# A change to a kernel

A Trainium2 kernel in raw Bass. Each change is traced through the code before it is run; then its result is given, and at the end why.

## The inputs

From the reference program:

~~~python
D_MODEL = 1024
BATCH = 1
SEQ = 512
DEPTH = 2
CTX_LEN = 256
GRID_W = 64
N_MIXERS = 3
EPS = 1e-6
ROPE_THETA = 10000.0
GLA_HEADS = 4
GLA_DK = D_MODEL // 2 // GLA_HEADS
GLA_DV = D_MODEL // GLA_HEADS
GLA_GATE_RANK = 16
GLA_TAU = 16.0
GLA_CHUNK = 64
DIFF_HD = 64
DIFF_HEADS = D_MODEL // (2 * DIFF_HD)
DIFF_QBLOCK = 128
SSD_DINNER = 2 * D_MODEL
SSD_HEADDIM = 64
SSD_HEADS = SSD_DINNER // SSD_HEADDIM
SSD_STATE = 128
SSD_GROUPS = 4
SSD_CONV = 5
SSD_CHUNK = 128
PEER_KEYS = 128
PEER_EXPERTS = PEER_KEYS * PEER_KEYS
PEER_HEADS = 8
PEER_DKEY = 256
PEER_TOPK = 16
PEER_CHUNK = 128
kernel_name = "hybrid_gla_diffattn_ssd_peer_dit"
~~~

The reference program's inputs, by name, type and shape:

~~~text
x: float32 [1, 512, 1024]
c: float32 [1, 1024]
ctx: float32 [1, 256, 1024]
c_ctx: float32 [1024]
norm1_g: float32 [2, 1024]
norm2_g: float32 [2, 1024]
w_mod: float32 [2, 1024, 6144]
b_mod: float32 [2, 6144]
peer_wq: float32 [2, 1024, 2048]
peer_subkeys: float32 [2, 2, 128, 128]
peer_u: float32 [2, 16384, 1024]
peer_v: float32 [2, 16384, 1024]
gla_w_in: float32 [1, 1024, 3104]
gla_w_alpha: float32 [1, 2, 16, 512]
gla_b_alpha: float32 [1, 2, 512]
gla_norm_g: float32 [1, 256]
gla_w_out: float32 [1, 1024, 1024]
diff_w_in: float32 [1, 1024, 3072]
diff_lambda: float32 [1, 4, 64]
diff_norm_g: float32 [1, 128]
diff_w_out: float32 [1, 1024, 1024]
ssd_w_in: float32 [0, 1024, 5184]
ssd_conv_w: float32 [0, 5, 3072]
ssd_conv_b: float32 [0, 3072]
ssd_dt_bias: float32 [0, 2, 32]
ssd_a_log: float32 [0, 2, 32]
ssd_d: float32 [0, 32]
ssd_norm_g: float32 [0, 2048]
ssd_w_out: float32 [0, 2048, 1024]
final_g: float32 [1024]
~~~

## The kernel

This version passes the check below. Parts that the changes do not touch are left out, as marked.

~~~python
import itertools
import math
from contextlib import ExitStack
import numpy as np
import concourse.bass as bass
from concourse import mybir
from concourse.alu_op_type import AluOpType as ALU
F32 = mybir.dt.float32
F32R = mybir.dt.float32r
U32 = mybir.dt.uint32
ACT = mybir.ActivationFunctionType
AX = mybir.AxisListType
ds = bass.ds
P = 128
D = 1024
C = D // P
NCTX = 256
NLAT = 512
T = NCTX + NLAT
# ... lines 20 to 23 left out
GLA_DV = D // GLA_HEADS
GLA_RANK = 16
GLA_TAU = 16.0
LEVELS = 7
TO_START, TO_END = LEVELS, LEVELS + 1
CHUNKS = T // P
CTX_CHUNKS = NCTX // P
FORWARD = list(range(CHUNKS))
BACKWARD = list(range(CTX_CHUNKS))[::-1] + list(range(CTX_CHUNKS, CHUNKS))[::-1]
NMASK = 2 * LEVELS + 1
HD = 64
DIFF_HEADS = D // (2 * HD)
GRID_W = 64
LAMBDA_INIT = 0.8 - 0.6 * math.exp(-0.3 * 1)
HEADS = 8
KEYS = 128
TOPK = 16
# ... lines 41 to 47 stand in the diff
MOD_EARLY = 2
GROUP = 2
QUAD = 4
TURN_UNITS = 2 * KEYS // QUAD
TURN_GLA, TURN_OUT = 8, (16, 12)
OUT_SLOTS = 4
TG = 32
MIXER_ARENA = 40288
# ... lines 56 to 62 stand in the diff
    for t in range(P):
        for level in range(LEVELS):
            b = 1 << level
            mid = t // (2 * b) * (2 * b) + b
            if t >= mid:
                m[0, mid:t + 1, level, t] = 1
                m[1, mid:t, level, t] = 1
            else:
                m[0, t + 1:mid, level, t] = 1
                m[1, t:mid, level, t] = 1
        m[0, :t + 1, TO_START, t] = 1
        m[0, t + 1:, TO_END, t] = 1
        m[1, t:, TO_START, t] = 1
        m[1, :t, TO_END, t] = 1
    return m.reshape(2, P, -1)
def gla_masks():
# ... lines 79 to 87 left out
def rope_tables():
    n = HD // 4
    freqs = np.float32(10000.0) ** (-np.arange(n, dtype=np.float32) / np.float32(n))
    rows = NLAT // GRID_W
    row = np.repeat(np.arange(rows), GRID_W).astype(np.float32)
    col = np.tile(np.arange(GRID_W), rows).astype(np.float32)
    angle = np.concatenate([row[:, None] * freqs, col[:, None] * freqs], -1).astype(np.float32)
    angle = np.tile(angle.T, (P // (HD // 2), 1)).astype(np.float64)
# ... lines 96 to 104 left out
class Chain:
    def __init__(self, sem):
        self.sem, self.base, self.n, self.turn = sem, 0, 0, None
    def loop(self, turn, per):
        self.turn, self.per = turn, per
    def inc(self, ins):
        ins.then_inc(self.sem, 1)
        self.n += 1
    def wait(self, engine):
        at = self.base + self.n
        engine.wait_ge(self.sem, at if self.turn is None else self.turn * self.per + at)
# ... lines 116 to 122 left out
def build(nc, a, out):
    ctx = ExitStack()
    with ctx:
        def sem(name):
            return ctx.enter_context(nc.semaphore(name))
        def sb(name, width, dt=F32):
            return ctx.enter_context(nc.sbuf_tensor(name, [P, width], dt))
        B = Names()
        B.a, B.out = a, out
        held, kept, B.used = {}, {}, []
        def stage_sem(name):
            if name not in held:
                held[name] = sem(name)
            B.used.append(held[name])
            return held[name]
        def kept_sem(name):
            if name not in kept:
                kept[name] = sem(name)
            return kept[name]
        B.sem, B.kept = stage_sem, kept_sem
        B.u_in, B.v_in = ([sem(f"peer_{x}_row_in{s}") for s in range(n)] for x, n in (("u", U_SLOTS), ("v", V_SLOTS)))
        B.rows_before = 0
        B.u_rows = [nc.dram_tensor(f"u_rows{layer}", (KEYS * KEYS, D), F32, kind="Internal").ap() for layer in range(DEPTH)]
        B.ps = ctx.enter_context(nc.psum_tensor("ps", [P, 8, 512], F32))
        B.h = sb("hidden", C * T)[:, :].rearrange("p (c t) -> p c t", c=C)
        with nc.sbuf_tensor("mixer_in_parts", [P, C * T], F32R) as whole:
            B.x_r = whole[:, :].rearrange("p (c t) -> p c t", c=C)
        B.x = sb("mixer_in", C * T)[:, :].rearrange("p (c t) -> p c t", c=C)
        B.mod = sb("modulation", DEPTH * 6 * C * 2)[:, :].rearrange("p (l k c s) -> p l k c s", l=DEPTH, k=6, s=2)
        small = sb("small", 4 * C + C + 5 * 2)
        B.gains = small[:, 0:5 * C].rearrange("p (n c) -> p n c", n=5)
        B.mod_bias = sb("mod_bias", DEPTH * 6 * C)[:, :]
        B.cond = sb("cond", 2 * C)[:, :].rearrange("p (c s) -> p c s", s=2)
        B.ident = sb("identity", P)
# ... lines 157 to 165 stand in the diff
        B.part_arena = sb("part_arena", PART_ARENA, F32R)
        B.best = sb("best", BEST)
# ... lines 168 to 173 stand in the diff
            made = stage(B, *args)
            made["used"] = B.used
            return made
        B.start_loads = [(B.h, a["hidden"]), (small[:, 0:5 * C], a["gains"])]
        stages = [make(modulation)]
        for layer, segs in ((0, (CTX, LAT)), (1, (LAT,))):
            project = make(project_out, a["gla_w_out"] if layer == 0 else a["diff_w_out"], segs[0][0], layer, segs)
            mixer = make(gla if layer == 0 else attention, project["ahead"])
            keys = make(product_keys, layer, segs)
            stages += [make(norm, layer, B.gains[:, layer], 0, 1, (CTX, LAT), 0, mixer["ahead"]),
                       mixer, project,
                       make(norm, layer, B.gains[:, 2 + layer], 3, 4, segs, SPARSE_TILES[layer], keys["ahead"]),
                       keys, make(peer, layer, segs)]
        stages += [make(norm, 1, B.gains[:, 4], None, None, (LAT,))]
        seen = set()
        for stage in stages:
            stage["again"] = [s for s in stage["used"] if s.name in seen]
            seen |= {s.name for s in stage["used"]}
        out_written = sem("out_written")
        stage_done, cleared = sem("stage_done"), sem("cleared")
        def run(engine, which):
            def meet():
                engine.drain().then_inc(stage_done, 1)
                meetings.append(1)
# ... lines 198 to 222 left out
            run(dve, "vector")
        @block.scalar
        def _(act):
            run(act, "scalar")
        @block.gpsimd
        def _(pool):
            run(pool, "gpsimd")
class Arena:
    def __init__(self, ap):
        self.ap, self.at = ap, 0
    def take(self, width, dt=None):
        v = self.ap[:, self.at:self.at + width]
        self.at += width
        return v if dt is None else v.bitcast(dt)
class ModTiles:
    def __init__(self, B, arenas, name, first, per, at):
# ... lines 239 to 245 stand in the diff
        sp.dma_start(self.w[slot].rearrange("p m c n -> p m (c n)"),
# ... lines 247 to 253 stand in the diff
                               start=c == 0, stop=c == C - 1)
        mm.then_inc(self.used, 1)
    def add(self, dve, n, tiles):
        at = ds(self.first + n * tiles, tiles)
        dve.tensor_tensor(self.B.mod.rearrange("p l k c s -> p (l k c) s")[:, at, :], self.out[:, 0:tiles, :],
                          self.B.mod_bias[:, at].unsqueeze(2).to_broadcast([P, tiles, 2]), ALU.add).then_inc(self.added, 1)
class ModGroups:
    def __init__(self, B):
        ar = Arena(B.peer_arena)
        ar.at = peer_lots_at(0)
        self.B, self.first = B, 6 * C
        self.w = [ar.take(MOD_GROUP * C * P).rearrange("p (m c n) -> p m c n", m=MOD_GROUP, c=C) for _ in range(3)]
        self.rows = [B.ps[0:2, bank, :] for bank in (0, 1, 6, 7)]
        self.out = B.ps[:, 5, 0:2 * MOD_GROUP * MOD_GROUPS].rearrange("p (m s) -> p m s", s=2)
        self.loaded = [B.sem(f"turn_loaded{s}") for s in range(3)]
        self.multiplied, self.moved, self.turned = (B.sem(x) for x in ("summed", "moved", "turn_turned"))
    def load(self, sp, n):
        sp.dma_start(self.w[n % 3].rearrange("p m c n -> p m (c n)"),
                     self.B.a["w_mod"][ds(self.first + n * MOD_GROUP, MOD_GROUP)].rearrange("m p c n -> p m (c n)")
                     ).then_inc(self.loaded[n % 3], 16)
    def multiply(self, pe, n):
        for c in range(C):
            mm = pe.matmul(self.rows[n % 4], self.B.cond[:, c, :], self.w[n % 3][:, :, c, :], start=c == 0, stop=c == C - 1)
        return mm
class RowTurner:
    def __init__(self, B, first, count, inside, outside):
# ... lines 280 to 282 left out
        self.loaded = [B.sem(f"turn_loaded{s}") for s in range(len(inside))]
        self.stored = [B.sem(f"turn_stored{s}") for s in range(len(outside))]
        self.turned = B.sem("turn_turned")
    def load(self, queue, n):
        s = n % len(self.inside)
        layer, at = divmod(self.first + n, TURN_UNITS)
        quad, half = divmod(at, 2)
        for r in (0, 2, 1, 3):
            queue.dma_start(self.inside[s][32 * r:32 * r + 32, :].rearrange("p (a n) -> p a n", a=4),
                            self.src[layer][QUAD * quad + r, :, 4 * half:4 * half + 4, :].rearrange("(a p) c i -> p a (c i)", a=4)
                            ).then_inc(self.loaded[s], 16)
    def begin(self, queue):
        for n in range(min(self.count, len(self.inside))):
            self.load(queue, n)
# ... lines 297 to 307 left out
    def follow(self, queue, n):
        layer, at = divmod(self.first + n, TURN_UNITS)
# ... lines 310 to 315 left out
        if n + len(self.inside) < self.count:
            self.load(queue, n + len(self.inside))
# ... lines 318 to 321 left out
def modulation(B):
    QUADS = 2 * C // 4
    ar = Arena(B.mixer_arena)
# ... lines 325 to 328 left out
    cond_in, cond_ready, start_in, summed, moved, turned = (
        B.sem(x) for x in ("cond_in", "cond_ready", "start_in", "summed", "moved", "turn_turned"))
    w_in = [B.sem(f"tile_in{n}") for n in range(QUADS)]
    def sync(sp):
        sp.dma_start(raw, B.a["cond"]).then_inc(cond_in, 16)
        sp.dma_start(B.mod_bias, B.a["b_mod"]).then_inc(cond_in, 16)
        for n in range(QUADS):
            at = slice(4 * n, 4 * n + 4)
            sp.dma_start(w[:, at].rearrange("p m c n -> p m (c n)"), B.a["w_mod"][at].rearrange("m p c n -> p m (c n)")
                         ).then_inc(w_in[n], 16)
            if n == 0:
                sp.dma_start(B.ident[:, :], B.a["ident"]).then_inc(cond_in, 16)
        for to, at in B.start_loads:
            sp.dma_start(to, at).then_inc(start_in, 16)
        sp.wait_ge(start_in, 16 * len(B.start_loads))
    def tensor(pe):
# ... lines 345 to 351 left out
        for n in range(QUADS):
            pe.wait_ge(w_in[n], 16)
# ... lines 354 to 365 left out
    def vector(dve):
        dve.wait_ge(cond_in, 48)
        dve.wait_ge(turned, QUADS)
        dve.tensor_tensor(B.mod.rearrange("p l k c s -> p (l k c) s")[:, 0:2 * C, :], out,
                          B.mod_bias[:, 0:2 * C].unsqueeze(2).to_broadcast([P, 2 * C, 2]), ALU.add)
    return {"sync": sync, "tensor": tensor, "scalar": scalar, "vector": vector}
def norm(B, layer, gain, shift, scale, segs, split=0, ahead=None):
    dst = B.x
    ar = Arena(B.peer_arena if split else B.mixer_arena)
# ... lines 375 to 377 left out
    sq = [ar.take(T) for _ in range(2)]
    ms, r, tmp = ar.take(T), ar.take(T), ar.take(T)
    factor = ar.take(C * 2).rearrange("p (c s) -> p c s", s=2)
    used, squared, root, chain_s, scaled, shifted, high, low, row_mm, row_ev = (
        B.sem(x) for x in ("used", "squared", "root", "chain", "scaled", "shifted", "high", "low", "row_mm", "row_ev"))
    rows_at = t0 + n - split * P
    def scalar(act):
        for c in range(C):
            act.wait_ge(used, c + 1)
# ... lines 387 to 389 left out
        if shift is not None:
            for c in range(C):
                act.wait_ge(scaled, c + 1)
                for (s0, m, which) in segs:
                    ins = act.activation(dst[:, c, s0:s0 + m], dst[:, c, s0:s0 + m], ACT.Identity,
                                         bias=B.mod[:, layer, shift, c, which:which + 1])
# ... lines 396 to 399 left out
    def tensor(pe):
        pe.sem_inc(used, 2)
        for c in range(C):
# ... lines 403 to 406 left out
            mm.then_inc(used, 1)
# ... lines 408 to 416 left out
    def vector(dve):
        chain = Chain(chain_s)
        if shift is not None:
            chain.inc(dve.scalar_tensor_tensor(out=factor, in0=B.mod[:, layer, scale], scalar=1.0,
# ... lines 421 to 424 left out
        dve.wait_ge(used, C + 2)
        for (s0, m, which) in segs:
            chain.inc(dve.tensor_scalar(ms[:, s0:s0 + m], B.ps[:, which, 0:m], 1.0 / D, EPS, ALU.mult, ALU.add))
# ... lines 428 to 455 left out
def gla(B, project_ahead):
    H, DV2 = GLA_HEADS, GLA_DV // P
    ar = Arena(B.mixer_arena)
    oT = ar.take(C * T).rearrange("p (c t) -> p c t", c=C)
# ... lines 460 to 462 left out
    lo = ar.take(T)
# ... lines 464 to 466 left out
    q, k = ([ar.take(T) for _ in range(2)] for _ in range(2))
# ... lines 468 to 474 left out
    q_b = ar.take(T)
    s_f = [ar.take(GLA_DV) for _ in range(2)]
    s_b = ar.take(CHUNKS * GLA_DV).rearrange("p (n v) -> p n v", n=CHUNKS)
    o = ar.take(DV2 * T).rearrange("p (v t) -> p v t", v=DV2)
    sq = masked[:, 0:DV2 * T].rearrange("p (v t) -> p v t", v=DV2)
    ms, r, tmp = dec[:, 0:T], dec[:, T:2 * T], masked[:, 0:T]
    ngain = ar.take(DV2)
    LOW = 2 * GLA_RANK + 1
    ps = B.ps
    MOD = 4 * C // H
    BESIDE = [range(MOD * s // CHUNKS, MOD * (s + 1) // CHUNKS) for s in range(CHUNKS)]
    mod = ModTiles(B, (ar, ar), "mod", 2 * C, 1, ps[:, 7, 0:2 * MOD])
    names = ("const_in", "w_in", "wv_in", "lo_mm", "lo_ev", "u_mm", "u_ev", "z_chain", "z_act", "la_ok", "passed",
# ... lines 488 to 490 left out
    (const_in, w_in, wv_in, lo_mm, lo_ev, u_mm, u_ev, z_chain, z_act, la_ok, passed,
     eb_mm, eb_ok, kd_ok, kt_mm, kt_ok, st_mm, st_ok,
     ex_mm, ex_ok, rf_ok, rb_ok, sc_mm, sc_read, pt_ok, fkt_mm, fkt_ok, fst_mm, fst_ok,
     o_mm, o_ev, sq_ok, ms_mm, ms_ok, root_ok, silu_ok, head_ok, dve_chain) = (
        B.kept("gla_" + x) if x in ("const_in", "w_in", "wv_in") else B.sem(x) for x in names)
# ... lines 496 to 517 left out
    turner = RowTurner(B, 0, BEFORE + UNITS_OF_HEAD * H, [rows_in[:, s * 2 * D:s * 2 * D + 2 * D] for s in range(2)],
                       [rows_in[:, 4 * D + s * D:5 * D + s * D] for s in range(2)])
    hidden_in = B.sem("hidden_in")
# ... lines 521 to 525 left out
    def weights(sp, h):
        sp.dma_start(wqkg, B.a["gla_w_qkg"][h]).then_inc(w_in, 16)
# ... lines 528 to 539 left out
    def sync(sp):
        turner.begin(sp)
        for m in range(2):
            mod.load(sp, m, m)
# ... lines 544 to 551 left out
        for h in range(H):
            at = BEFORE + UNITS_OF_HEAD * h
            for s in range(CHUNKS):
                for m in BESIDE[s]:
                    if MOD * h + m + 2 < MOD * H:
                        mod.load(sp, MOD * h + m + 2, m % 2)
# ... lines 558 to 574 left out
    def tensor(pe):
# ... lines 576 to 586 left out
        def unit(h, par, u, pieces=(0, 1)):
# ... lines 588 to 590 left out
            if 0 in pieces:
# ... lines 592 to 595 left out
                if what != Z:
                    pe.wait_ge(wv_in if what == V else w_in, 16 * h + 16)
# ... lines 598 to 609 left out
        def head(h, par, first, last):
# ... lines 611 to 623 left out
            for s in range(CHUNKS):
# ... lines 625 to 638 left out
                for m in BESIDE[s]:
                    mod.multiply(pe, MOD * h + m, m % 2, m)
# ... lines 641 to 648 left out
            pe.wait_ge(mod.added, h + 1)
            for c in FORWARD:
# ... lines 651 to 677 left out
                for n in range(DV2):
                    half = slice(n * P, n * P + P)
                    more = [(v[par][:, c, half], pT)]
                    if c:
                        more.append((s_f[c % 2][:, half], q_f))
                    if c != BACKWARD[0]:
                        more.append((s_b[:, c, half], q_b[:, c * P:c * P + P]))
# ... lines 685 to 692 left out
        pe.sem_inc(mod.used, 2)
# ... lines 694 to 698 left out
    def scalar(act):
        def unit(h, par, u):
# ... lines 701 to 716 left out
            else:
                s0, m, _ = part
                act.sem_inc(passed, 1)
# ... lines 720 to 723 left out
        def silu(h):
            act.wait_ge(u_ev, NP * h + NP)
            act.sem_inc(passed, 1)
# ... lines 727 to 779 left out
    def vector(dve):
# ... lines 781 to 811 left out
        def head(h, par, first, last):
# ... lines 813 to 841 left out
            dve.wait_ge(mod.used, MOD * h + MOD + 2)
            mod.add(dve, h, MOD)
# ... lines 844 to 895 left out
def project_out(B, w_dram, t_first, layer, segs):
    ar = Arena(B.mixer_arena)
    mixed = ar.take(C * T).rearrange("p (c t) -> p c t", c=C)
    w = [ar.take(C * P).rearrange("p (c n) -> p c n", c=C) for _ in range(OUT_SLOTS)]
    w_in = [B.kept(f"out_w_in{s}") for s in range(OUT_SLOTS)]
    w_before = C // OUT_SLOTS * layer
    summed, added = (B.sem(x) for x in ("summed", "added"))
    count = TURN_OUT[layer]
    turner = RowTurner(B, (TURN_GLA + (2 * CHUNKS + 1) * GLA_HEADS, 2 * TURN_UNITS - count)[layer], count, [ar.take(2 * D) for _ in range(4)],
                       [ar.take(D) for _ in range(4)])
    def turns(n):
        return range(count * n // C, count * (n + 1) // C)
    def ahead(sp, n):
        sp.dma_start(w[n % OUT_SLOTS], w_dram[n]).then_inc(w_in[n % OUT_SLOTS], 16)
# ... lines 910 to 918 left out
    def tensor(pe):
        for n in range(C):
            pe.wait_ge(w_in[n % OUT_SLOTS], 16 * (w_before + n // OUT_SLOTS + 1))
# ... lines 922 to 927 left out
    def vector(dve):
        dve.sem_inc(added, 2)
        for n in range(C):
# ... lines 931 to 933 left out
            for (s0, m, which) in segs:
                h = B.h[:, n, s0:s0 + m]
                ins = dve.scalar_tensor_tensor(out=h, in0=B.ps[:, 2 * (n % 2) + which, 0:m],
                                               scalar=B.mod[:, layer, 2, n, which:which + 1], in1=h, op0=ALU.mult, op1=ALU.add)
            ins.then_inc(added, 1)
    return {"ahead": ahead, "sync": sync, "tensor": tensor, "vector": vector}
def attention(B, project_ahead):
    H, QT, KT = DIFF_HEADS, NLAT // P, T // P
    ar = Arena(B.mixer_arena)
    mixed = ar.take(C * T).rearrange("p (c t) -> p c t", c=C)
# ... lines 944 to 946 left out
    q, k = ([ar.take(n) for _ in range(2)] for n in (NLAT, T))
    v = [ar.take(T).rearrange("p (n v) -> p n v", n=KT) for _ in range(2)]
    p = [[ar.take(T) for _ in range(2)] for _ in range(2)]
# ... lines 950 to 953 left out
    ps = B.ps
# ... lines 955 to 957 left out
    (const_in, w_in0, w_in1, u_mm, u_ev, turn_mm, turn_read, cos_chain, qk_ok, s_mm, max_ok,
     exp_ok, p_ok, at_mm, at_ev, o_mm, o_ev, o_used, sq_ok, ms_mm, ms_ok, root_ok,
     lam_a, lam_b, lam_chain, soft_chain, finish_chain) = (
        B.kept("att_" + x) if x in ("const_in", "w_in0", "w_in1") else B.sem(x) for x in names)
    w_in = (w_in0, w_in1)
# ... lines 963 to 969 left out
    turner = RowTurner(B, FIRST_UNIT, 2 * TURN_UNITS - TURN_OUT[1] - FIRST_UNIT, [ar.take(2 * D) for _ in range(2)],
                       [ar.take(D) for _ in range(4)])
# ... lines 972 to 981 left out
    def weights(sp, n):
        sp.dma_start(w[n % 2], B.a["diff_w_in"][n]).then_inc(w_in[n % 2], 16)
    def ahead(sp):
        weights(sp, 0)
        for to, name in ((cos, "cos"), (sin, "sin"), (swap, "swap"), (lam_in, "diff_lambda"), (ngain, "diff_norm_g")):
# ... lines 987 to 1005 left out
    def tensor(pe):
        def unit(n, par, u):
# ... lines 1008 to 1026 left out
            pe.wait_ge(w_in[par], 8 * n - 8 * par + 16)
# ... lines 1028 to 1139 left out
    def vector(dve):
# ... lines 1141 to 1200 left out
        for n in range(2):
            at = 2 * n * HD
            lam_steps.done(dve, dve.tensor_tensor(tmp[:, 0:HD], lam_in[:, at:at + HD], lam_in[:, at + HD:at + 2 * HD], ALU.mult))
            lam_steps.done(dve, dve.tensor_reduce(lam[:, n:n + 1], tmp[:, 0:HD], AX.X, ALU.add))
        dve.sem_inc(lam_a, 1)
        dve.wait_ge(lam_b, 1)
        lam_steps.done(dve, dve.tensor_tensor(lam[:, 4:5], lam[:, 3:4], lam[:, 2:3], ALU.subtract))
        lam_steps.done(dve, dve.tensor_scalar(lam[:, 4:5], lam[:, 4:5], -LAMBDA_INIT, None, ALU.add))
        lam_steps.done(dve, dve.tensor_scalar(ngain, ngain, 1.0 - LAMBDA_INIT, None, ALU.mult))
        prologue(unit)
        heads(dve, head)
        for _ in finish(H - 1):
            pass
    return {"ahead": ahead, "sync": sync, "tensor": tensor, "scalar": scalar, "vector": vector}
def best_of(B, tiles):
    n = tiles * 2 * HEADS * TOPK
# ... lines 1217 to 1223 stand in the diff
    at = (slice(None),) * n
    return [(to[at + (slice(0, 16),)], a[at + (slice(0, 1),)].to_broadcast(c + [TOPK]), b),
            (to[at + (slice(16, 72),)].rearrange("p (r k) -> p r k" if n == 1 else "p h (r k) -> p h r k", r=7),
             a[at + (slice(1, 8),)].unsqueeze(n + 1).to_broadcast(c + [7, 8]),
             b[at + (slice(0, 8),)].unsqueeze(n).to_broadcast(c + [7, 8])),
            (to[at + (slice(72, 80),)], a[at + (slice(8, 16),)], b[at + (slice(0, 1),)].to_broadcast(c + [8]))]
def iota_at(layer):
    return (6 + 3 * SPARSE_TILES[layer] + 6 + V_SLOTS) * P + 2 * D
def peer_lots_at(layer):
    return (6 + 3 * SPARSE_TILES[layer] + 6 + V_SLOTS + 1 + 2 + 3 + 3) * P + 2 * D + 2 * HEADS
def product_keys(B, layer, segs):
    t0, n_tok = segs[0][0], sum(seg[1] for seg in segs)
    tiles = n_tok // P
    top, top_i = best_of(B, tiles)
    ar, parts = Arena(B.peer_arena), Arena(B.part_arena)
    w_raw = [ar.take(C * P) for _ in range(2)]
    keys = ar.take(2 * P).rearrange("p (z k) -> p z k", z=2)
    w = [parts.take(2 * C * P).rearrange("p (s c n) -> p s c n", s=2, c=C) for _ in range(2)]
    q = [ar.take(T) for _ in range(2)]
# ... lines 1243 to 1245 left out
    w_in, w_before = [B.kept(f"keys_w_in{s}") for s in range(2)], 16 * HEADS * layer
    names = ("const_in", "w_high", "w_split", "q_mm", "q_ev", "s_mm", "s_ev", "chain", "passed")
    const_in, w_high, w_split, q_mm, q_ev, s_mm, s_ev, chain_s, passed = (
        B.kept("keys_const_in") if x == "const_in" else B.sem(x) for x in names)
    ps = B.ps
# ... lines 1251 to 1254 left out
    iota = B.peer_arena[:, iota_at(layer):iota_at(layer) + P]
    iota_in = B.sem("iota_in")
# ... lines 1257 to 1259 left out
    def settle(dve):
        dve.sem_inc(passed, 1)
    def load(sp, j, z):
        sp.dma_start(w_raw[z], B.a["peer_wq"][layer, j].rearrange("p c n -> p (c n)")).then_inc(w_in[z], 16)
    def ahead(sp):
        sp.dma_start(keys, B.a["subkeys"][layer]).then_inc(const_in, 16)
        for z in range(2):
            load(sp, z, z)
    def sync(sp):
        for j in range(2, 2 * HEADS):
            sp.wait_ge(w_split, j + 1)
            load(sp, j, j % 2)
            if groups and j in (4, 7, 10):
                groups.load(sp, (j - 4) // 3)
        sp.dma_start(iota, B.a["iota"]).then_inc(iota_in, 16)
        sp.wait_ge(iota_in, 16)
    def tensor(pe):
# ... lines 1277 to 1292 left out
        pe.sem_inc(q_mm, 2)
# ... lines 1294 to 1303 left out
        if groups:
            for n in range(MOD_EARLY):
                pe.wait_ge(groups.loaded[n], 16)
                groups.multiply(pe, n)
            pe.wait_ge(groups.loaded[MOD_EARLY], 16)
    def scalar(act):
        act.sem_inc(q_ev, 2)
        def split_w(j, z):
            act.wait_ge(w_in[z], 8 * j - 8 * z + 16 + w_before)
# ... lines 1313 to 1328 left out
    def gpsimd(pool):
        pool.sem_inc(w_split, 2)
# ... lines 1331 to 1335 left out
    def vector(dve):
        chain = Chain(chain_s)
        dve.sem_inc(s_ev, 2)
        with dve.Fori(0, HEADS) as i:
            chain.loop(i, 2 * (5 * tiles + 2) + 10 * len(ahead_tiles))
            for z in range(2):
# ... lines 1342 to 1354 left out
                dve.sem_inc(s_ev, 1)
# ... lines 1356 to 1397 left out
def peer(B, layer, segs):
# ... lines 1399 to 1402 left out
    steps = ns * PAIRS
    LOT, LOT_ACT = 8, 4
    LOTS, PER_TILE = P // LOT, PAIRS // GROUP
# ... lines 1406 to 1409 left out
    u_ring, v_ring, ps = B.u_ring, B.v_ring, B.ps
    ar, spare = Arena(B.peer_arena), Arena(B.spare_arena)
    cand_space = [spare.take(PAIRS * TOPK) for _ in range(2)]
    cand = [x[:, 0:HEADS * CAND].rearrange("p (h k) -> p h k", h=HEADS) for x in cand_space]
    eq = [x.rearrange("p (h k a) -> p h k a", h=HEADS, a=TOPK) for x in cand_space]
    digit_u, bits = [ar.take(PAIRS, U32) for _ in range(2)], [ar.take(PAIRS, U32) for _ in range(4)]
    u_index, v_index = ([ar.take(PAIRS, U32) for _ in range(ns)] for _ in range(2))
    weight = [ar.take(PAIRS) for _ in range(ns)]
    score, act_out, share = ([ar.take(PAIRS) for _ in range(2)] for _ in range(3))
    diag = [ar.take(P) for _ in range(V_SLOTS)]
    y_tok = [ar.take(D) for _ in range(2)]
    iota = ar.take(P)
    assert ar.at == iota_at(layer) + P
    kept, kept_j = kept_best(B)
    digit = [ar.take(PAIRS) for _ in range(2)]
    chosen = [ar.take(PAIRS) for _ in range(3)]
    total, inv = ar.take(HEADS), ar.take(HEADS)
    turned = ar.take(3 * P).rearrange("p (n t) -> p n t", n=3)
    at = ar.at
    out = [ar.take(KEYS * TG).rearrange("p (j t) -> p j t", j=KEYS) for _ in range(2)]
    row, col = ([ar.take(LOT * P).rearrange("p (t k) -> p t k", t=LOT) for _ in range(2)] for _ in range(2))
    apart = y_tok[0][:, 0:LOT_ACT * P].rearrange("p (t k) -> p t k", t=LOT_ACT)
    IN_GROUPS = MOD_GROUP * MOD_GROUPS
# ... lines 1433 to 1439 stand in the diff
    v_space = [ar.take(D)] + [B.best[:, x * D:x * D + D] for x in range(3)] + [B.spare_arena[:, 3 * D:]]
    v = v_space[:BUFS]
    g = [ar.take(QUAD * dense_tok).rearrange("p (n j t) -> p n j t", j=QUAD, t=TG) for _ in range(2)]
    gelu, wt = ([ar.take(dense_tok) for _ in range(2)] for _ in range(2))
    parts = Arena(B.peer_arena_r)
    parts.at = ar.at
    u_high = [parts.take(C * P).rearrange("p (c i) -> p c i", c=C) for _ in range(2)]
    parts.at = at
    u_low = [parts.take(C * P).rearrange("p (c i) -> p c i", c=C) for _ in range(BUFS)]
    x_dense = B.x[:, :, t0:t0 + dense_tok]
    x_low = B.x_r[:, :, t0:t0 + dense_tok]
    x_high = B.part_arena[:, 0:C * dense_tok].rearrange("p (c t) -> p c t", c=C)
    PASSES = ((u_high, x_high), (u_high, x_low), (u_low, x_high))
    y_dense = [u[n].rearrange("p c i -> p (c i)") for n in range(nd)]
    names = ("index_ok", "shifted", "exp_ok", "chosen_ok", "chain", "passed", "score_ok", "gelu_ok", "diag_ok", "s0_mm", "s0_ev",
             "share_ok", "y_ok", "choice_mm", "choice_ev", "row_ok", "row_act_ok", "apart_ok", "col_ok", "g_mm", "g_ev",
             "g_out0", "g_out1", "g_in0", "g_in1",
             "s_mm", "act_ok", "wt_ok", "y_mm", "x_split", "u_rounded", "u_split", "back_mm", "added", "y_ev")
    (index_ok, shifted, exp_ok, chosen_ok, chain_s, passed, score_ok, gelu_ok, diag_ok, s0_mm, s0_ev,
     share_ok, y_ok, choice_mm, choice_ev, row_ok, row_act_ok, apart_ok, col_ok, g_mm, g_ev,
     g_out0, g_out1, g_in0, g_in1,
     s_mm, act_ok, wt_ok, y_mm, x_split, u_rounded, u_split, back_mm, added, y_ev) = (B.sem(x) for x in names)
    g_out, g_in = (g_out0, g_out1), (g_in0, g_in1)
    u_in, v_in = ([B.sem(f"{x}_in{s}") for s in range(BUFS)] for x in ("tile", "v"))
    u_row_in, v_row_in, before = B.u_in, B.v_in, B.rows_before
    B.rows_before += steps
    grid = [P, HEADS, TOPK, TOPK]
    u_table, v_table = B.u_rows[layer], B.a["peer_v"].rearrange("l e d -> (l e) d")
    v_dram = B.a["peer_v"][layer].rearrange("(i j) d -> i j d", j=KEYS)
# ... lines 1469 to 1474 stand in the diff
        x = chosen[2] if ORDER[n] < nd else weight[ORDER[n] - nd]
        return x.rearrange("p (h k) -> p h k", h=HEADS)
    def groups_beside(lot):
        return range(AHEAD + (PER_TILE - AHEAD) * lot // BATCH, AHEAD + (PER_TILE - AHEAD) * (lot + 1) // BATCH)
    def groups_of(j):
        n = (ns - 1) * PER_TILE
        return range(PER_TILE + n * j // KEYS, PER_TILE + n * (j + 1) // KEYS)
    def back_at(s):
        if s == ns - 1:
            return range(0)
        first = 2 if s == 0 else next(j for j in range(KEYS) if (s + 1) * PER_TILE in groups_of(j)) + 3
        return range(first, first + 2)
    def sync(sp):
        if mod:
            for n in range(MOD_EARLY + 1, MOD_GROUPS):
# ... lines 1490 to 1507 stand in the diff
                if j >= 2 * QUAD:
                    sp.wait_ge(wt_ok, j - QUAD)
                sp.dma_start(g[j // QUAD % 2].rearrange("p n j t -> p n (j t)"),
                             B.g_dram[0:nd * P // TG, :, j * TG:(j + QUAD) * TG].rearrange("n i k -> i n k")
                             ).then_inc(g_in[j // QUAD % 2], 16)
            if j >= BUFS:
                sp.wait_ge(s_mm, j - BUFS + 1)
            sp.dma_start(u[j % BUFS].rearrange("p c i -> p (c i)"), B.a["peer_u"][layer, j].rearrange("p c i -> p (c i)")
                         ).then_inc(u_in[j % BUFS], 16)
            if j >= BUFS:
                sp.wait_ge(y_mm, j - BUFS + 1)
            sp.dma_start(v[j % BUFS], v_dram[:, j, :]).then_inc(v_in[j % BUFS], 16)
    def gpsimd(pool):
        for k in range(steps):
            s, m = divmod(k, PAIRS)
            if m == 0:
                pool.wait_ge(index_ok, s + 2 if s else 1)
            elif k == PAIRS // 2:
# ... lines 1526 to 1533 stand in the diff
                else:
                    pool.wait_ge(y_ok, k - V_SLOTS + 1 - PAIRS)
            pool.indirect_dma_start(v_ring[:, k % V_SLOTS, :], None, v_table,
                                    bass.IndirectOffsetOnAxis(v_index[s][:, m:m + 1], 0)).then_inc(v_row_in[k % V_SLOTS], 16)
    def tensor(pe):
        def spread(a):
            for m in range(GROUP * a, GROUP * a + GROUP):
                pe.wait_ge(diag_ok, m + 1)
                pe.wait_ge(v_row_in[m % V_SLOTS], 16 * ((before + m) // V_SLOTS) + 16)
                for half in range(2):
                    mm = pe.matmul(ps[:, 2 + half, :], diag[m % V_SLOTS], v_ring[:, m % V_SLOTS, half * 512:half * 512 + 512],
                                   start=m == 0, stop=m == PAIRS - 1)
                mm.then_inc(s0_mm, 1)
        def turn(n):
            pe.wait_ge(chosen_ok, n + 2)
            for x in range(3):
                mm = pe.transpose(ps[:, 4, x * P:x * P + P], chosen[x], B.ident[:, :])
# ... lines 1551 to 1571 left out
            pe.wait_ge(v_in[j % BUFS], 16 * (j // BUFS) + 16)
            pe.wait_ge(wt_ok, j + 1)
            for n in range(nd):
                for half in range(2):
                    mm = pe.matmul(ps[:, 2 * n + half, :], wt[j % 2][:, n * P:n * P + P], v[j % BUFS][:, half * 512:half * 512 + 512],
                                   start=j == 0, stop=j == KEYS - 1)
            mm.then_inc(y_mm, 1)
        def back(n, rows, first):
            if n >= 2:
                pe.wait_ge(added, 4 * first + C * (n - 1))
            for c in range(C):
                bank = (6, 0)[n % 2] + c // 4
                mm = pe.transpose(ps[:, bank, c % 4 * P:c % 4 * P + P], rows[:, c * P:c * P + P], B.ident[:, :])
            mm.then_inc(back_mm, 1)
        def turn_group(n):
            pe.wait_ge(groups.moved, n + 1)
            for m in range(MOD_GROUP):
# ... lines 1589 to 1595 stand in the diff
                if n >= 4:
                    pe.wait_ge(groups.moved, n - 3)
                groups.multiply(pe, n).then_inc(groups.multiplied, 1)
                turn_group(n - MOD_EARLY)
            for n in range(MOD_GROUPS - MOD_EARLY, MOD_GROUPS):
                turn_group(n)
            pe.wait_ge(mod.added, 1)
        for a in range(AHEAD - 1):
            spread(a)
        for n in range(nd):
# ... lines 1606 to 1613 stand in the diff
        spread(PER_TILE - 1)
        pe.wait_ge(x_split, 2)
        scores(0)
        backs = 0
        pe.wait_ge(s0_ev, 1)
        pe.wait_ge(g_ev, 2 * BATCH + 2)
        for j in range(KEYS):
            if j + 1 < KEYS:
                scores(j + 1)
            for s in range(ns - 1):
                if j in back_at(s):
                    if s == 0:
                        pe.wait_ge(s0_ev, 1)
                    else:
                        pe.wait_ge(y_ok, s * PAIRS)
                    if backs:
                        pe.wait_ge(added, 4 * backs)
                    for x in range(4):
                        c = 4 * back_at(s).index(j) + x
                        mm = pe.transpose(ps[:, 7, x * P:x * P + P], y_tok[s % 2][:, c * P:c * P + P], B.ident[:, :])
# ... lines 1634 to 1640 left out
        pe.wait_ge(y_ok, (ns - 1) * PAIRS)
        back(nd, y_tok[(ns - 1) % 2], backs)
    def scalar(act):
        def move(n):
# ... lines 1645 to 1648 left out
            act.copy(across[n % 2], groups.rows[n % 4]).then_inc(groups.moved, 1)
# ... lines 1650 to 1653 left out
        def gelus(a):
            s, m = divmod(GROUP * a, PAIRS)
            act.wait_ge(score_ok, GROUP * a + GROUP)
            act.activation(act_out[s % 2][:, m:m + GROUP], score[s % 2][:, m:m + GROUP], ACT.Gelu).then_inc(gelu_ok, 1)
        def rows(n):
# ... lines 1659 to 1683 left out
        act.sem_inc(g_ev, 2)
        act.sem_inc(row_act_ok, 1)
        if mod:
# ... lines 1687 to 1689 left out
        if mod:
# ... lines 1691 to 1696 left out
        for n in range(nd):
            for x in range(LOTS):
                at = n * LOTS + x
                rows(at)
# ... lines 1701 to 1712 left out
        act.wait_ge(s0_mm, PAIRS)
        act.copy(y_tok[0], ps[:, 2:4, :].rearrange("p b n -> p (b n)")).then_inc(s0_ev, 1)
# ... lines 1715 to 1726 left out
    def vector(dve):
        chain = Chain(chain_s)
        def settle():
            dve.sem_inc(passed, 1)
# ... lines 1731 to 1759 left out
        def decode(n, part, parts):
            here_i = top_i[:, ORDER[n]]
            some, some_h = (slice(x * part // parts, x * (part + 1) // parts) for x in (PAIRS, HEADS))
            jj = kept_j[n % 2].rearrange("p h k -> p (h k)")[:, some]
            r_u, c_u, r, c, nine, eight = (x[:, some] for x in (*digit_u, *digit, *chosen[0:2]))
            wide = [P, PAIRS // parts, TOPK]
# ... lines 1766 to 1792 left out
            if ORDER[n] >= nd:
                s = ORDER[n] - nd
                to_v, to_u = v_index[s][:, some], u_index[s][:, some]
# ... lines 1796 to 1808 left out
                chain.done(dve, dve.tensor_tensor(to_u, b0, b2, ALU.bitwise_or))
                dve.sem_inc(index_ok, 1)
                yield
        def choose(n):
            best = kept[n % 2]
            if n >= SEARCHED[layer]:
                yield from search(n)
            chain.done(dve, dve.tensor_tensor(gate(n), best, best[:, :, 0:1].to_broadcast([P, HEADS, TOPK]), ALU.subtract))
            dve.sem_inc(shifted, 1)
            parts = 2 if n == 0 else 1
            for part in range(parts):
                yield from decode(n, part, parts)
            dve.wait_ge(exp_ok, n + 1)
            chain.done(dve, dve.tensor_reduce(total, gate(n), AX.X, ALU.add))
            chain.done(dve, dve.reciprocal(inv, total))
            chain.done(dve, dve.tensor_tensor(gate(n), gate(n), inv.unsqueeze(2).to_broadcast([P, HEADS, TOPK]), ALU.mult))
            dve.sem_inc(chosen_ok, 1)
# ... lines 1826 to 1833 stand in the diff
            dve.wait_ge(gelu_ok, a + 1)
            for m in range(GROUP * a, GROUP * a + GROUP):
                if m >= V_SLOTS:
                    dve.wait_ge(s0_mm, m - V_SLOTS + 1)
                dve.tensor_scalar(diag[m % V_SLOTS], B.ident[:, :], act_out[0][:, m:m + 1], weight[0][:, m:m + 1],
                                  ALU.mult, ALU.mult).then_inc(diag_ok, 1)
        def spread(a):
            s, m = divmod(GROUP * a, PAIRS)
            cols = slice(m, m + GROUP)
            dve.wait_ge(gelu_ok, a + 1)
            dve.tensor_tensor(share[s % 2][:, cols], act_out[s % 2][:, cols], weight[s][:, cols], ALU.mult).then_inc(share_ok, 1)
            dve.wait_ge(share_ok, a + 1 - PER_TILE)
            for k in range(GROUP * a, GROUP * a + GROUP):
                m = k % PAIRS
                to, rows, w = y_tok[s % 2], v_ring[:, k % V_SLOTS, :], share[s % 2][:, m:m + 1]
                dve.wait_ge(v_row_in[k % V_SLOTS], 16 * ((before + k) // V_SLOTS) + 16)
                if m == 0:
                    if s >= 2:
                        dve.wait_ge(back_mm, 2 * (s - 1))
                    dve.tensor_scalar(to, rows, w, None, ALU.mult).then_inc(y_ok, 1)
                else:
                    dve.wait_ge(y_ok, k - PAIRS)
                    dve.scalar_tensor_tensor(out=to, in0=rows, scalar=w, in1=to, op0=ALU.mult, op1=ALU.add).then_inc(y_ok, 1)
# ... lines 1857 to 1870 left out
        def add_back(tile, c, x):
            here = B.h[:, c, t0 + tile * P:t0 + tile * P + P]
            dve.scalar_tensor_tensor(out=here, in0=x, scalar=B.mod[:, layer, 5, c, which(tile):which(tile) + 1], in1=here,
                                     op0=ALU.mult, op1=ALU.add).then_inc(added, 1)
        if mod:
            dve.sem_inc(mod.added, 1)
# ... lines 1877 to 1884 left out
                ahead += 1
        assert ahead == AHEAD
        for n in range(nd):
            dve.wait_ge(choice_mm, n + 1)
            dve.tensor_copy(turned, ps[:, 4, 0:3 * P].rearrange("p (n t) -> p n t", n=3)).then_inc(choice_ev, 1)
            dve.wait_ge(choice_ev, n + 1)
            beside = itertools.chain(*(choose(n + 2 + x) for x in range(BESIDE[n])))
            for x in range(LOTS):
                lot(n * LOTS + x)
                for _ in range(BESIDE[n]):
                    next(beside, None)
                for a in groups_beside(n * LOTS + x):
                    products(a)
                    diagonals(a - 1)
            for _ in beside:
                pass
# ... lines 1901 to 1907 stand in the diff
            dve.tensor_tensor(B.mod.rearrange("p l k c s -> p (l k c) s")[:, at, :], groups.out,
                              B.mod_bias[:, at].unsqueeze(2).to_broadcast([P, IN_GROUPS, 2]), ALU.add)
        dve.wait_ge(x_split, 1)
        dve.tensor_tensor(x_low, x_dense, x_high.bitcast(F32), ALU.subtract).then_inc(x_split, 1)
        for j in range(2):
            split_u(j)
        backs = 0
        for j in range(KEYS):
            for a in groups_of(j):
                products(a)
                if a > PER_TILE:
                    spread(a - 1)
            dve.wait_ge(act_ok, j + 1)
            if j % QUAD == 0:
                dve.wait_ge(g_in[j // QUAD % 2], 16 * (j // QUAD // 2) + 16)
            if j >= 2:
# ... lines 1924 to 1943 left out
def rows(w):
    k, m = w.shape
    return w.reshape(k // P, P, m).transpose(1, 0, 2)
def layout(i):
    f = {n: np.asarray(x) for n, x in i.items()}
    a = {}
    a["hidden"] = rows(np.concatenate([f["ctx"][0], f["x"][0]], 0).T)
    a["cond"] = rows(np.stack([f["c_ctx"], f["c"][0]], 1))
    a["w_mod"] = np.concatenate([columns(f["w_mod"][l]) for l in range(DEPTH)], 0)
    a["b_mod"] = f["b_mod"].reshape(DEPTH * 6 * C, P).T
    gains = [f["norm1_g"][0], f["norm1_g"][1], f["norm2_g"][0], f["norm2_g"][1], f["final_g"]]
    a["gains"] = np.stack(gains).reshape(5 * C, P).T
    hk = GLA_HEADS * P
    w = f["gla_w_in"][0]
    q, k, v, g = w[:, :hk], w[:, hk:2 * hk], w[:, 2 * hk:2 * hk + D], w[:, 2 * hk + D:2 * hk + 2 * D]
    a["gla_w_qkg"] = np.stack([np.concatenate([rows(q[:, n * P:n * P + P]), rows(k[:, n * P:n * P + P]),
                                               rows(g[:, n * GLA_DV:(n + 1) * GLA_DV])], 2) for n in range(GLA_HEADS)])
    a["gla_w_v"] = np.stack([rows(v[:, n * GLA_DV:(n + 1) * GLA_DV]) for n in range(GLA_HEADS)])
    a["gla_w_lo"] = rows(w[:, 2 * hk + 2 * D:])
# ... lines 1963 to 1965 left out
    a["gla_norm_g"] = f["gla_norm_g"][0].reshape(-1, P).T
    a["gla_w_out"] = columns(f["gla_w_out"][0])
    w = f["diff_w_in"][0]
    a["diff_w_in"] = np.stack([np.concatenate([rows(w[:, n * D + h * P:n * D + h * P + P]) for n in range(3)], 2)
# ... lines 1970 to 1979 left out
    a["ones_row"] = np.ones((1, T), np.float32)
# ... lines 1981 to 1983 left out
def kernel(**inputs):
# ... lines 1985 to 1993 left out
    return np.ascontiguousarray(y.transpose(2, 1, 0)).reshape(1, NLAT, D)
~~~

## The check

Each version is built for the chip and then run in the instruction-level simulator with its race detector on. The run must end, and the outputs must be finite and agree with the reference within bounds. A version can fail by a data race, a semaphore race, a deadlock, NaN or inf, wrong values, a read of memory that it has not written, or a refusal by the build. The simulator fills memory that was never written with NaN and refuses most reads of bytes that still belong to an earlier tile.

## Change 1, to the kernel above

~~~diff
--- before.py
+++ after.py
@@ -41,7 +41,7 @@
 PAIRS = HEADS * TOPK
 CAND = 10 * 8
 SEARCHED = (0, 0)
-U_SLOTS, V_SLOTS = 4, 8
+U_SLOTS, V_SLOTS = 5, 8
 SPARSE_TILES = (3, 2)
 MOD_GROUP = 4
 MOD_GROUPS = 7
@@ -56,7 +56,9 @@
 PART_ARENA = 4 * D
 KEYS_AHEAD = 2 * C * P + 2 * P
 BEST = T // P * 2 * HEADS * TOPK * 2
-PEER_ARENA = MIXER_ARENA - (U_SLOTS + V_SLOTS) * D - PART_ARENA - BEST
+RING_SLOTS = 2 * C * T // D
+PEER_ARENA = MIXER_ARENA - RING_SLOTS * D - PART_ARENA - BEST
+KEPT_AT = PEER_ARENA - 4 * PAIRS - D - 5 * 16
 LOWEST = -3.0e38
 def gla_range_sums():
     m = np.zeros((2, P, LEVELS + 2, P), np.float32)
@@ -157,9 +159,9 @@
         B.ones = sb("ones", P)
         with nc.sbuf_tensor("mixer_arena", [P, MIXER_ARENA], F32) as whole:
             B.mixer_arena = whole
-        with nc.sbuf_tensor("expert_rows", [P, (U_SLOTS + V_SLOTS) * D], F32) as whole:
+        with nc.sbuf_tensor("expert_rows", [P, RING_SLOTS * D], F32) as whole:
             rows = whole[:, :].rearrange("p (s d) -> p s d", d=D)
-            B.u_ring, B.v_ring = rows[:, 0:U_SLOTS, :], rows[:, U_SLOTS:, :]
+            B.u_ring, B.v_ring = [rows[:, x, :] for x in range(RING_SLOTS - V_SLOTS)], rows[:, RING_SLOTS - V_SLOTS:, :]
         B.xr = sb("ffn_in_parts", 2 * C * T, F32R)[:, :].rearrange("p (s c t) -> p s c t", s=2, c=C)
         with nc.sbuf_tensor("spare_arena", [P, PART_ARENA], F32) as whole:
             B.spare_arena = whole
@@ -168,6 +170,7 @@
         with nc.sbuf_tensor("peer_part_arena", [P, PEER_ARENA], F32R) as whole:
             B.peer_arena_r = whole
         B.peer_arena = sb("peer_arena", PEER_ARENA)
+        B.u_ring.append(B.peer_arena[:, KEPT_AT + 4 * PAIRS:KEPT_AT + 4 * PAIRS + D])
         B.g_dram = nc.dram_tensor("gates", (T // TG, P, KEYS * TG), F32, kind="Internal").ap()
         def make(stage, *args):
             B.used = []
@@ -239,7 +242,7 @@
         self.B, self.first, self.per = B, first, per
         self.w = [ar.take(per * C * P).rearrange("p (m c n) -> p m c n", m=per, c=C) for ar in arenas]
         self.out = at.rearrange("p (m s) -> p m s", s=2)
-        self.w_in = [B.sem(f"{name}_w_in{s}") for s in range(2)]
+        self.w_in = [B.sem(f"{name}_w_in{s}") for s in range(len(self.w))]
         self.used, self.summed, self.added = (B.sem(f"{name}_{x}") for x in ("w_used", "summed", "added"))
     def load(self, sp, n, slot):
         sp.wait_ge(self.used, n + 1)
@@ -247,7 +250,7 @@
                      self.B.a["w_mod"][ds(self.first + n * self.per, self.per)].rearrange("m p c n -> p m (c n)")
                      ).then_inc(self.w_in[slot], 16)
     def multiply(self, pe, n, slot, at):
-        pe.wait_ge(self.w_in[slot], 8 * n - 8 * slot + 16)
+        pe.wait_ge(self.w_in[slot], 16 // len(self.w) * n - 16 // len(self.w) * slot + 16)
         for m in range(self.per):
             for c in range(C):
                 mm = pe.matmul(self.out[:, at + m, :], self.w[slot][:, m, c, :], self.B.cond[:, c, :],
@@ -1217,7 +1220,7 @@
     return [B.best[:, s * n:s * n + n].rearrange("p (n h z k) -> p n h z k", n=tiles, h=HEADS, z=2) for s in range(2)]
 def kept_best(B):
     ar = Arena(B.peer_arena)
-    ar.at = PEER_ARENA - 4 * PAIRS
+    ar.at = KEPT_AT
     return [[ar.take(PAIRS, dt).rearrange("p (h k) -> p h k", h=HEADS) for _ in range(2)] for dt in (None, U32)]
 def pairs_that_may_win(a, b, to):
     c, n = list(to.shape[:-1]), len(to.shape) - 1
@@ -1433,7 +1436,7 @@
     MOD = 6 * C - IN_GROUPS
     groups = ModGroups(B) if layer == 0 else None
     across = [y_tok[0][0:2, n * MOD_GROUP * P:(n + 1) * MOD_GROUP * P] for n in range(2)]
-    mod = ModTiles(B, (ar, Arena(y_tok[1])), "mod", 6 * C + IN_GROUPS, 1, ps[:, 5, 2 * IN_GROUPS:12 * C]) if layer == 0 else None
+    mod = ModTiles(B, (Arena(y_tok[1]),), "mod", 6 * C + IN_GROUPS, 1, ps[:, 5, 2 * IN_GROUPS:12 * C]) if layer == 0 else None
     assert at == peer_lots_at(layer)
     ar.at = at
     u = [ar.take(C * P).rearrange("p (c i) -> p c i", c=C) for _ in range(BUFS)]
@@ -1469,6 +1472,8 @@
     ORDER = [nd] + list(range(nd)) + list(range(nd + 1, tiles))
     BESIDE = [1] * (nd - 1) + [ns - 1]
     EXP_AT = [(8,) if x == 1 else (5, 12) for x in BESIDE]
+    def u_slot(k):
+        return (before + k) % U_SLOTS
     def which(tile):
         return 0 if t0 + tile * P < NCTX else 1
     def gate(n):
@@ -1490,18 +1495,17 @@
                 if n >= MOD_EARLY + 3:
                     sp.wait_ge(groups.multiplied, n - MOD_EARLY - 2)
                 groups.load(sp, n)
-            for n in range(2):
-                mod.load(sp, n, n)
+            mod.load(sp, 0, 0)
         for n in range(nd * P // TG):
             if mod:
-                for m in range(4 * n + 2, min(4 * n + 6, MOD)):
-                    mod.load(sp, m, m % 2)
+                for m in range(2 * n + 1, min(2 * n + 3, MOD)):
+                    mod.load(sp, m, 0)
             sp.wait_ge(g_ev, 2 * TG // LOT * (n + 1) + 2)
             sp.dma_start(B.g_dram[n], out[n % 2].rearrange("p j t -> p (j t)")).then_inc(g_out[n % 2], 16)
         for s in range(2):
             sp.wait_ge(g_out[s], 16 * (nd * P // TG // 2))
         if mod:
-            sp.wait_ge(mod.used, 2 + MOD)
+            sp.wait_ge(mod.used, 1 + MOD)
         sp.wait_ge(chosen_ok, tiles)
         for j in range(KEYS):
             if j % QUAD == 0:
@@ -1526,8 +1530,8 @@
                 pool.wait_ge(index_ok, 2)
             if k >= U_SLOTS:
                 pool.wait_ge(score_ok, k - U_SLOTS + 1)
-            pool.indirect_dma_start(u_ring[:, k % U_SLOTS, :], None, u_table,
-                                    bass.IndirectOffsetOnAxis(u_index[s][:, m:m + 1], 0)).then_inc(u_row_in[k % U_SLOTS], 16)
+            pool.indirect_dma_start(u_ring[u_slot(k)], None, u_table,
+                                    bass.IndirectOffsetOnAxis(u_index[s][:, m:m + 1], 0)).then_inc(u_row_in[u_slot(k)], 16)
             if k >= V_SLOTS:
                 if k - V_SLOTS < PAIRS:
                     pool.wait_ge(s0_mm, k - V_SLOTS + 1)
@@ -1589,7 +1593,7 @@
                 mm = pe.transpose(groups.out[:, n * MOD_GROUP + m, :], across[n % 2][:, m * P:m * P + P], B.ident[0:2, 0:2])
             mm.then_inc(groups.turned, 1)
         if mod:
-            pe.sem_inc(mod.used, 2)
+            pe.sem_inc(mod.used, 1)
             for n in range(MOD_EARLY, MOD_GROUPS):
                 if n > MOD_EARLY:
                     pe.wait_ge(groups.loaded[n % 3], 16 * ((n - MOD_EARLY - 1) // 3) + 16)
@@ -1606,8 +1610,8 @@
             turn(n)
             for x in range(LOTS):
                 at = n * LOTS + x
-                if mod and at < MOD:
-                    mod.multiply(pe, at, at % 2, at)
+                if mod and at % 2 == 0 and at // 2 < MOD:
+                    mod.multiply(pe, at // 2, 0, at // 2)
                 lot(at)
                 for a in groups_beside(at):
                     spread(a - 1)
@@ -1826,8 +1830,8 @@
         def products(a):
             for k in range(GROUP * a, GROUP * a + GROUP):
                 s, m = divmod(k, PAIRS)
-                dve.wait_ge(u_row_in[k % U_SLOTS], 16 * ((before + k) // U_SLOTS) + 16)
-                rows = u_ring[:, k % U_SLOTS, :].rearrange("p (c d) -> p c d", c=C)
+                dve.wait_ge(u_row_in[u_slot(k)], 16 * ((before + k) // U_SLOTS) + 16)
+                rows = u_ring[u_slot(k)].rearrange("p (c d) -> p c d", c=C)
                 dve.scalar_tensor_tensor(out=rows, in0=rows, scalar=1.0, in1=B.x[:, :, rows_at + s * P:rows_at + s * P + P],
                                          op0=ALU.mult, op1=ALU.mult, accum_out=score[s % 2][:, m:m + 1]).then_inc(score_ok, 1)
         def diagonals(a):
@@ -1901,7 +1905,7 @@
             dve.wait_ge(g_mm, 2 * LOTS * (n + 1))
         diagonals(PER_TILE - 1)
         if mod:
-            dve.wait_ge(mod.used, MOD + 2)
+            dve.wait_ge(mod.used, MOD + 1)
             mod.add(dve, 0, MOD)
             at = ds(6 * C, IN_GROUPS)
             dve.wait_ge(groups.turned, MOD_GROUPS)
~~~

### Trace

1. Hunks in the diff's order.
   - `U_SLOTS` goes from 4 to 5. `peer_u_row_in{s}` gains one semaphore.
   - `RING_SLOTS` and `KEPT_AT` are new, and `PEER_ARENA` is rewritten.
   - `u_ring` becomes a list of slices of `expert_rows`, and `append` adds a slice of `peer_arena`.
   - `ModTiles` sizes `w_in` and its wait by `len(self.w)`.
   - `kept_best` moves to `KEPT_AT`.
   - Peer's `mod` keeps one buffer, `y_tok[1]`.
   - `u_slot` replaces `k % U_SLOTS` in the gathers and in `products`.
   - The sync loop loads two tiles per trip, and waits become `1 + MOD`.
   - PE's first increment of `mod.used` becomes 1, with a multiply on every second lot.
   - DVE waits for `MOD + 1`.

2. Constants. `RING_SLOTS` = 2·8·768/1024 = 12, which equals the old 4 + 8. `BEST` = 6·2·8·16·2 = 3072. `PEER_ARENA` = 40288 − 12288 − 4096 − 3072 = 20832, unchanged, so SBUF totals do not move. `KEPT_AT` = 20832 − 512 − 1024 − 80 = 19216. The kept arrays take 19216..19728 and the fifth u slot 19728..20752, with 80 words spare.

3. Ring construction. `range(RING_SLOTS - V_SLOTS)` gives four u slices, and `rows[:, 4:, :]` gives eight v slots. `append` runs after `B.peer_arena = sb(...)`, so the list has five `[P, 1024]` entries. `rearrange("p (c d) -> p c d", c=C)` fits each. The gather fills all 1024 words before DVE reads them, and the slice is SBUF from partition 0, as its partner operand is.

4. Does anything in layer 0's first phase overlap 19216..20752? `peer_lots_at(0)` = 38·128 + 2048 + 16 = 6928. `out` takes 8192 and `row`, `col` take 4096, ending at exactly 19216. `ModGroups` takes three times 4096 from 6928, also ending at 19216. The old first buffer of `mod` sat at 19216..20240 and is gone with `(Arena(y_tok[1]),)`. For layer 1 the start is 6544 and the end 18832. No overlap.

5. Does the dense phase overlap? `v_space` has five entries, so `v[j % BUFS]` bounds `BUFS` at 5; the line with its value is left out. Taking 5 in layer 0: u ends at 12048, the one v buffer at 13072, g (2·4·384) at 16144, gelu and wt at 17680, `u_high` at 19728. The fifth slot starts there, so gathers for the later sparse tiles stay clear of it. `u_low` starts again at 6928 and ends at 12048.

6. `u_high[1]` is 18704..19728 and now covers the kept arrays. Can a split write it while `choose` still reads kept? `BESIDE` = [1, 1, 2] finishes `choose(2)` to `choose(5)` beside the lots, and `for _ in beside: pass` empties the generators. Each `choose` ends in `dve.sem_inc(chosen_ok, 1)`, after `chain.done` calls that follow the kept reads. SP has `sp.wait_ge(chosen_ok, tiles)` ahead of the first u load, and splitting needs that load. The order reaches from the last kept read to the first `u_high` write. `SEARCHED` = (0, 0) puts every search in this stage, so kept is written under the new address too. In layer 1 the dense buffers end at or below 17808.

7. u ring counts. Layer 0 has `before` 0 and `steps` 384. k = 0..4 take slots 0..4. k = 5 takes slot 0 and waits for `score_ok` 1, meaning product 0 is finished. The product of k = 5 on that slot waits for 16·(5//5) + 16 = 32. k = 383 takes slot 3 and waits for 16·76 + 16 = 1232; residue 3 has seen 77 gathers by then, and 77·16 = 1232.

8. Layer 1 starts at `before` 384, not a multiple of 5. `u_slot(0)` = 4; prior uses of slot 4 are 4, 9, ..., 379, which is 76. The wait is 16·(384//5) + 16 = 1232, the 77th gather. k = 1 takes slot 0: 77 prior uses, wait 16·77 + 16 = 1248. k = 5 takes slot 4 again after `score_ok` 1. Both gather and product use `u_slot`, and the v ring still works with `k % V_SLOTS` because 384 is a multiple of 8.

9. Semaphore ambiguity in the u ring: at most one gather per slot is outstanding, since the next waits for `score_ok` of its user. Full multiples of 16 on one slot therefore mean landed data, the condition the Trainium skill's DMA page gives.

10. Single mod buffer. `MOD` = 48 − 28 = 20. PE raises `mod.used` to 1; `load(0)` waits for 1. `multiply(0)` waits for 16·0 + 16 and raises it to 2; `load(1)` waits for 2. `multiply(19)` waits for 320 and brings it to 21. SP and DVE both wait for 21. With one buffer, a load is issued only when the previous matmuls have finished. For gla `len` is 2 and the expression is `8 * n - 8 * slot + 16`, unchanged.

11. Lots and loads. There are 48 lots; even lots 0..38 run multiplies 0..19. SP trip n = 0 loads tiles 1 and 2, n = 1 loads 3 and 4, n = 9 loads 19, and `range(21, 20)` is empty afterwards. Lot 4n needs tile 2n, loaded in trip n−1; lot 4n+2 needs 2n+1 from trip n.

12. Can this deadlock against the stores? In trip n SP waits for multiply 2n+1, issued just before lot 4n+2. PE reaching it needs lots through 4n+1, which write `out[n % 2]` and need store n−2. That store and store n−1 were issued before trip n. At n = 2: lots 8 and 9 need store 0, already issued; load 6 then follows multiply 5 at lot 10. At n = 9: lot 38 needs tile 19 after multiply 18 at lot 36. No cycle. The pool queue depends on `score_ok`, `index_ok` and `s0_mm`, none behind SP's new order.

13. PSUM. `mod.out` is bank 5, columns 56..96; index `at // 2` runs to 19, columns 94 and 95. Later multiplies set `start` in bank 5, which by the Trainium skill's PSUM page clears bits and not data; earlier tiles' sums stay readable. DVE reads after 21. The printed lot-phase code names banks 2, 3 and 4 besides; the lot matmuls' banks are left out, but the old multiplies already ran beside them.

14. `y_tok[1]` is 1024 words, exactly C·P. `across` and `apart` use `y_tok[0]`. DVE first writes `y_tok[1]` in the dense loop's `spread` for s = 1, after its wait for 21. `mod_w_in1` is simply absent from this stage, and `mod_w_in0` remains in `used`, hence in `again`.

15. Weighing. The riskiest new access is the `u_high` write over the kept arrays, closed by `sp.wait_ge(chosen_ok, tiles)`; next is the fifth slot against the end of `u_high`, which meet exactly at 19728. What remains is unseen uses of the arena's end or of `U_SLOTS` in left-out lines. Every printed count and address agrees, so the forecast is a pass.

Verdict before the run: it passes the check (chance of passing: 88 in 100).

### Result

The version passed the check.

## Why change 1 passed

A near version failed with a data race:

~~~text
RaceCondition: Single-core race (core 0)
WRITE(peer_part_arena) without proper synchronization with prior op WRITE(peer_arena) that updates peer_u_row_in4 to 416, but this WRITE only waited on peer_u_row_in4 >= 400. The prior op is SDMA packets on SWDGE queue 0 (qPoolDynamic) engines 0,1,2,3,4,5,6,7,8,9,10,11,12,13,14,15 (#258 on engine 0).
[cut]
~~~

From that version to this one:

~~~diff
--- before.py
+++ after.py
@@ -59,4 +59,5 @@
 RING_SLOTS = 2 * C * T // D
 PEER_ARENA = MIXER_ARENA - RING_SLOTS * D - PART_ARENA - BEST
+KEPT_AT = PEER_ARENA - 4 * PAIRS - D - 5 * 16
 LOWEST = -3.0e38
 def gla_range_sums():
@@ -170,5 +171,5 @@
             B.peer_arena_r = whole
         B.peer_arena = sb("peer_arena", PEER_ARENA)
-        B.u_ring.append(B.peer_arena[:, PEER_ARENA - 4 * PAIRS - D:PEER_ARENA - 4 * PAIRS])
+        B.u_ring.append(B.peer_arena[:, KEPT_AT + 4 * PAIRS:KEPT_AT + 4 * PAIRS + D])
         B.g_dram = nc.dram_tensor("gates", (T // TG, P, KEYS * TG), F32, kind="Internal").ap()
         def make(stage, *args):
@@ -1220,5 +1221,5 @@
 def kept_best(B):
     ar = Arena(B.peer_arena)
-    ar.at = PEER_ARENA - 4 * PAIRS
+    ar.at = KEPT_AT
     return [[ar.take(PAIRS, dt).rearrange("p (h k) -> p h k", h=HEADS) for _ in range(2)] for dt in (None, U32)]
 def pairs_that_may_win(a, b, to):
~~~

The tight place is the fifth u slot, which lives in `peer_arena` and is refilled by gathers while the dense loop writes `u_high` through `peer_part_arena`. With BUFS at its bound of 5, layer 0's dense buffers run from 6928 to `u_high`'s end: u to 12048, v to 13072, g to 16144, `gelu` and `wt` to 17680, `u_high` to 19728. `KEPT_AT` = 19216 puts the slot at `KEPT_AT + 4 * PAIRS` = 19728, ending at 20752. They meet and do not overlap.

The near version placed the slot at `PEER_ARENA - 4 * PAIRS - D` = 19296, ending at 20320, so it shared 19296..19728 with `u_high[1]`. Its message fits: 400 is 25 gathers into slot 4 (k = 124, tile 0's last there), 416 is k = 129, a later tile's. The message names the tensors, not the lines; the writer is likely a `u_high` split.

The new cost is `u_high[1]` over the kept arrays at 19216..19728. These are dead by then: every `choose` ends before `sp.wait_ge(chosen_ok, tiles)` passes, and the dense u loads come after it. The deciding rule comes from code and message: aliased words need an order, and the reported write had waited for 400, not for the later tile's gather that makes 416.

On a chip. No chip run of this version is shown, and a pass in the simulator leaves that open.

The trace in hindsight. The forecast was right. Step 5 decided it: it laid the dense buffers end to end and found `u_high` stopping at 19728, where the slot starts. Step 6 closed the overlap with the kept arrays. Recounting the arena sums, ring counts, mod waits and load trips: no number is false. Step 12's last sentence is: its list of the pool queue's waits leaves out `y_ok`, and `s0_mm` does stand behind SP's tile loads, since PE issues `spread` after the `mod.multiply` that waits for them. The run ended all the same, so no deadlock follows from it. Step 5 took BUFS as 5 from the length of `v_space`, since its line is left out; the near message supports it, because with 4 buffers `u_high` would end at 18704 and clear the near slot at 19296. Step 13 leaned partly on the lot matmuls' unseen banks; this run reports no conflict there. Step 15 ranked the kept overlap above the slot boundary, yet the near failure was at the boundary.

To carry over. When a ring slot is placed in an arena that a later phase reuses while the ring is still filling, add up that phase's buffers under every alias of the arena and check that the slot starts at or past their end. Data moved into the overlapped words instead must be dead before the first write there, by a wait that can be named.
